# A change to a kernel

A Trainium2 kernel in raw Bass. Each change is traced through the code before it is run; then its result is given, and at the end why.

## The inputs

From the reference program:

~~~python
D_MODEL = 1024
BATCH = 1
SEQ = 256
DEPTH = 4
N_MIXERS = 3
GRID_W = 64
D_FF = 2816
NORM_EPS = 1e-6
HG_HEADS = 8
HG_DK = D_MODEL // HG_HEADS
HG_DV = D_MODEL // HG_HEADS
HG_CHUNK = 16
NA_HEADS = 16
NA_HEAD_DIM = D_MODEL // NA_HEADS
NA_WIN_R = 8
NA_WIN_C = 16
MLA_HEADS = 16
MLA_Q_LORA = 768
MLA_KV_LORA = 256
MLA_NOPE = 64
MLA_ROPE = 32
MLA_V = 64
ROPE_THETA = 10000.0
Q_BLOCK = 128
N_A = (DEPTH + 2) // 3
N_B = (DEPTH + 1) // 3
N_C = DEPTH // 3
NEG_INF = -1e30
DEPTH_2 = 2
N_A_2 = DEPTH_2 // 2
N_B_2 = DEPTH_2 - N_A_2
LRU_WIDTH = D_MODEL
LRU_HEADS = 8
LRU_BLOCK = LRU_WIDTH // LRU_HEADS
LRU_CONV = 4
LRU_C = 8.0
N_HEADS = 8
HEAD_DIM = D_MODEL // N_HEADS
D_FF_2 = 3 * D_MODEL
FFN_CONV = 3
DN_ALPHA = (2 * DEPTH_2) ** 0.25
DN_BETA = (8 * DEPTH_2) ** -0.25
LN_EPS = 1e-5
_drawn_inputs = setup_inputs
def setup_inputs(seed=0):
    out = dict(first_inputs(seed))
    for name, value in second_inputs(seed + 1).items():
        if name != "x":
            out[name + "_2"] = value
    return out
def setup_inputs(seed=0):
    import zlib
    import numpy as np
    out = dict(_drawn_inputs(seed))
    spreads = {}
    factors = {'ffn2_norm': 3.065,
     'hg_g_norm': 2.95,
     'na_q_norm': 8.0,
     'na_k_norm': 8.0,
     'mla_q_a_norm': 8.0,
     'mla_kv_a_norm': 8.0,
     'mla_q_norm': 8.0,
     'mla_k_norm': 8.0,
     'lru_b_in_2': 6.131,
     'lru_conv_b_2': 6.204,
     'lru_b_gates_2': 34.857,
     'lru_b_out_2': 64.0,
     'ffn_conv_b_2': 8.0,
     'ln_g_2': 2.708,
     'ln_b_2': 6.14}
    for name, (base, spread) in spreads.items():
        noise = np.random.default_rng([zlib.crc32(name.encode()), seed]).standard_normal(out[name].shape)
        drawn = base * np.exp(spread * noise) if base else spread * noise
        out[name] = __import__('jax').numpy.asarray(drawn.astype(out[name].dtype))
    for name, factor in factors.items():
        out[name] = (out[name] * factor).astype(out[name].dtype)
    return out
~~~

## The kernel

This version passes the check below. Parts that the changes do not touch are left out, as marked.

~~~python
# ... lines 1 to 4 stand in the diff
from concourse import mybir
F32 = mybir.dt.float32
F32R = mybir.dt.float32r
I32 = mybir.dt.int32
ALU = mybir.AluOpType
ACT = mybir.ActivationFunctionType
AX = mybir.AxisListType
P = 128
T = 256
TT = T // P
D = 1024
KD = D // P
RAW, SPLIT = 6, 7
HALF = 1024
NORM_EPS = 1e-6
LN_EPS = 1e-5
ALPHA = (2 * 2) ** 0.25
FF_CHUNKS = 2816 // 256
PARAMETERS_AT, SET_UP_AT = 3, 4
CF_CHUNKS = 3072 // 256
HG_PAIRS = 4
HG_PARTS = (1, 2, 0, 3, 4)
S_BANKS = (0, 1, 6)
A_BANKS = (0, 1, 6, 7)
MS_BANKS = (4, 4, 0, 2)
HALVES_LAST = (0, 0, 1, 1, 2, 2, 3, 4, 5)
LEVELS = 8
SCORES = LEVELS + 1
HALVES_AHEAD = 4
Z_MIN = -43.0
NA_H, NA_D, GRID_W, NA_RUN = 16, 64, 64, 6 * 31 + 64
NA_ROWS, NA_COLS = 15, 31
MLA_H, MLA_QK, MLA_NOPE, MLA_ROPE, MLA_V = 16, 96, 64, 32, 64
ST_H, ST_N = 8, 3 * P
LRU_H = 8
def sublayers():
    out, hg = [], 0
    for layer in range(4):
        out.append(("ffn", 2 * layer, layer))
        if layer % 3 == 0:
            out.append(("hg", hg, layer))
            hg += 1
        else:
            out.append(("na" if layer == 1 else "mla", 0, layer))
        out.append(("ffn", 2 * layer + 1, layer))
    return out + [("lru", 0, 0), ("cffn", 0, 0), ("stick", 0, 1), ("cffn", 1, 1)]
AS_FLOAT32 = {"lru": range(4, 5)}
TILES = {"ffn": 3 * FF_CHUNKS, "hg": 5 * HG_PAIRS + 4, "na": 16, "mla": 19, "lru": 13,
         "cffn": 3 * CF_CHUNKS, "stick": 16}
class Const:
    IDENT, ONES, HALVES, DUP, ROT, Q_ROPE, K_COS, K_SIN, COLS, CAUSAL, RUNS, END = (
        0, 128, 256, 384, 448, 512, 768, 1024, 1280, 1344, 1472, 1856)
class Par:
    FFN1, MIX, FFN2 = 0, 32, 64
    LB, GN, QA, KVA = 96, 128, 130, 136
    LIN_B, LCONV_W, LCONV_B, LGATE_B, LA = 138, 154, 186, 194, 210
    CW, CB = 218, 218 + 288
    END = 218 + 288 + 96
    GROUPS = [(0, 32), (32, 106), (138, 80), (218, 96), (314, 96), (410, 96), (506, 96)]
class Chain:
    def __init__(self, eng, sem):
        self.eng, self.sem, self.n, self.add = eng, sem, 0, None
    def __call__(self, ins, wait=True):
        self.n += 1
        ins.then_inc(self.sem, 1)
        if wait:
            self.eng.wait_ge(self.sem, self.n if self.add is None else self.n + self.add)
    def loop(self, i, per):
        self.add, self.start, self.per = i * per, self.n, per
    def end(self, rounds):
        assert self.n - self.start == self.per, (self.n - self.start, self.per)
        self.n += self.per * (rounds - 1)
        self.add = None
def build(nc, A, out, subs=None):
    subs = subs if subs is not None else sublayers()
    NS = len(subs)
    base, t = [], 0
    for kind, _, _ in subs:
        base.append(t)
        t += TILES[kind]
# ... lines 85 to 90 left out
        order = [(t, h) for t in range(t0, t1) for h in range(2)]
# ... lines 92 to 101 left out
    pos = {u: i for i, u in enumerate(units)}
# ... lines 103 to 106 left out
    nth = {u: n for n, u in enumerate(split_units)}
    def split_units_of(s):
        return [u for u in units_of(s) if u in nth]
    def units_to(n):
        return max(pos[(n - 1, 0)], pos[(n - 1, 1)]) + 1
    with ExitStack() as ctx:
# ... lines 113 to 116 left out
        ring = sb("ring", [P, RAW, HALF])
# ... lines 118 to 124 left out
        level_mask = sb("level_mask", [P, LEVELS, P], I32)
        par = sb("par", [P, Par.END])
# ... lines 127 to 129 left out
        na_gain = sb("na_gain", [P, 2])
        mla_gain = sb("mla_gain", [P, 3])
# ... lines 132 to 149 left out
        class Carve:
            def __init__(self, at=0):
                self.at = at
            def __call__(self, *shape):
# ... lines 154 to 159 left out
                elif len(shape) == 3:
                    v = v.rearrange("p (a b c) -> p a b c", a=shape[0], b=shape[1])
                elif len(shape) == 4:
                    v = v.rearrange("p (a b c d) -> p a b c d", a=shape[0], b=shape[1], c=shape[2])
                return v
        raw_in = [sem(f"raw_in{s}") for s in range(RAW)]
        hi_done, lo_done, unit_done = sem("hi_done"), sem("lo_done"), sem("unit_done")
        ident_in, gains_in, mask_in = sem("ident_in"), sem("gains_in"), sem("mask_in")
        x_in = [sem(f"x_in{n}") for n in range(2)]
        const_in, par_in, na_in, ln_in, brow_in, stored = (
            sem("const_in"), sem("par_in"), sem("na_in"), sem("ln_in"), sem("brow_in"), sem("stored"))
# ... lines 171 to 178 left out
        y_part = sem("y_part")
        gate_scaled, z_read, p_mean = sem("gate_scaled"), sem("z_read"), sem("p_mean")
        ln_stats, ln_rstd = sem("ln_stats"), sem("ln_rstd")
        gate_act, conv_ready = sem("gate_act"), sem("conv_ready")
        hidden, hidden_high, hidden_ready = sem("hidden"), sem("hidden_high"), sem("hidden_ready")
        q_saved, z_clamped, sig_ready, f_ready, prod_ready, o_split = (
            sem("q_saved"), sem("z_clamped"), sem("sig_ready"), sem("f_ready"), sem("prod_ready"), sem("o_split"))
        v_saved, g_saved, g_clamped, g_sig, sg_ready = (
            sem("v_saved"), sem("g_saved"), sem("g_clamped"), sem("g_sig"), sem("sg_ready"))
        k_doubled, q_doubled, dk_ready = sem("k_doubled"), sem("q_doubled"), sem("dk_ready")
        k_made, q_made, a_psum, a_plain, a_masked = (
            sem("k_made"), sem("q_made"), sem("a_psum"), sem("a_plain"), sem("a_masked"))
        o_psum, sq_ready, ms_psum, rs_ready, o_ready = (
            sem("o_psum"), sem("sq_ready"), sem("ms_psum"), sem("rs_ready"), sem("o_ready"))
        p_sq, p_ms, p_rs, p_out, p_v = sem("p_sq"), sem("p_ms"), sem("p_rs"), sem("p_out"), sem("p_v")
        s_psum, s_biased, s_max, s_exp, s_prob, s_turned, s_turned_sb, s_out, s_saved = (
            sem("s_psum"), sem("s_biased"), sem("s_max"), sem("s_exp"), sem("s_prob"), sem("s_turned"),
            sem("s_turned_sb"), sem("s_out"), sem("s_saved"))
        c_high, c_sq, c_ms, c_split = sem("c_high"), sem("c_sq"), sem("c_ms"), sem("c_split")
        u_row, u_cols, u_copied, c_root = sem("u_row"), sem("u_cols"), sem("u_copied"), sem("c_root")
        rope_var, rope_scale, rope_sq, rope_ms, k_eps = (
            sem("rope_var"), sem("rope_scale"), sem("rope_sq"), sem("rope_ms"), sem("k_eps"))
        rope_scaled, rope_turned, rope_key, rope_spread = (
            sem("rope_scaled"), sem("rope_turned"), sem("rope_key"), sem("rope_spread"))
        kn_sq, kn_saved, kn_ms, kn_mean, kn_rs, k_fin, mv_saved = (
            sem("kn_sq"), sem("kn_saved"), sem("kn_ms"), sem("kn_mean"), sem("kn_rs"), sem("k_fin"), sem("mv_saved"))
        q_sq, q_fin, q_ms, q_mean, q_root = sem("q_sq"), sem("q_fin"), sem("q_ms"), sem("q_mean"), sem("q_root")
        s_inv = sem("s_inv")
        o_high, s_high, l_high = sem("o_high"), sem("s_high"), sem("l_high")
        kd_ready = sem("kd_ready")
        conv_raw = sem("conv_raw")
        l_tap = sem("l_tap")
        l_y, l_x, l_conv, l_gates, l_sig, l_a, l_mid, l_root, l_out, l_in = (
            sem("l_y"), sem("l_x"), sem("l_conv"), sem("l_gates"), sem("l_sig"), sem("l_a"), sem("l_mid"),
            sem("l_root"), sem("l_out"), sem("l_in"))
        t_l, t_sfx, t_w = sem("t_l"), sem("t_sfx"), sem("t_w")
        wc = Carve()
        ff_silu, ff_hid = wc(2, 512), wc(2, 512)
        cf_raw = wc(2, 2, 2, 2 + T)
        cf_out = wc(2, 2, 2, T)
        cf_gelu = wc(2, 512)
        wc = Carve()
        hg_q, hg_kq, hg_prod, hg_dk = wc(2, 512), wc(2, 4, 512), wc(1024), wc(2, 512)
        hg_v, hg_g, hg_kd = wc(2, TT, 256), wc(2, 512), wc(512)
        hg_z, hg_gz = wc(2, 512), wc(1, 512)
        hg_A = wc(2, 2, 4, P)
        hg_o = wc(4, 512)
        hg_sq, hg_rs = (xn[:, c:c + 1, 0:512] for c in range(2))
        par_rows = work[:, 12000:12000 + 7 * P].rearrange("p (g n) -> p g n", g=7)
        NA_R0 = WORK - NA_H * NA_RUN
        na_R = work[:, NA_R0:].rearrange("p (h n) -> p h n", h=NA_H)
        wc = Carve()
        na_q, na_k, na_v = wc(8, T), wc(8, T), wc(TT, D)
        na_p = wc(4, TT, T)
        na_pT = work[:, wc.at:wc.at + 4 * TT * T].rearrange("p (a b c) -> p a b c", a=4, b=TT)
        na_sq, na_rs = wc(2, 512), wc(2, 512)
        at_s, na_b = (xn[:, c, :].rearrange("p (a b t) -> p a b t", a=2, b=TT) for c in range(2))
        na_e, na_e2 = wc(T), wc(T)
        assert wc.at <= NA_R0
        wc = Carve()
        ml_q, ml_k, ml_v = wc(16, T), wc(16, T), wc(TT, D)
        ml_pT = work[:, wc.at:wc.at + 4 * TT * T].rearrange("p (a b c) -> p a b c", a=4, b=TT)
        ml_ksq = wc(4, 512)
        ml_ks, ml_var, ml_w = wc(2, 512), wc(1, 512), wc(1, 512)
        ml_u, ml_e, ml_rope, ml_gq = wc(2, T), wc(T), wc(T), wc(T)
        ml_r2 = ml_w[:, 0, 0:T]
        ml_w0, ml_kr = ml_w[:, 0, T:2 * T], ml_var[:, 0, 0:T]
        ml_turn, ml_turn2 = ml_ks[:, 0, 0:T], ml_ks[:, 0, T:2 * T]
        ml_krsq = ml_ks[:, 1, 0:T]
        ml_sq = xn[:, 0, :].rearrange("p (a b t) -> p a b t", a=2, b=2)
        ml_qsq = xn[:, 1, :].rearrange("p (a n) -> p a n", a=2)
        ml_p = xn[:, :, :].rearrange("p t (a b c) -> p (t a) b c", a=2, b=TT)
        def latents(a, b):
            four = a.rearrange("p c (k t) -> p (c k) t", k=2)
            return [four[:, 2 + k, :] for k in range(2)] + [b[:, k, :] for k in range(4)] + [four[:, k, :] for k in range(2)]
        ml_c_hi, ml_c_lo = latents(hid_hi, lat_hi), latents(hid_lo, lat_lo)
        wc = Carve()
        st_q, st_k, st_v = wc(8, T), wc(8, T), wc(TT, D)
        st_p, st_pT, st_l, st_s = wc(4, ST_N), wc(2, ST_N), wc(2, ST_N), wc(2, ST_N)
        wc = Carve()
# ... lines 259 to 265 stand in the diff
        mla_rq = setup[:, 8:8 + TT * MLA_H].rearrange("p (h t) -> p h t", t=TT)
        spc_ready = sem("spc_ready")
        def norms_before(s):
            return before(s, dict(ffn=1, hg=1, na=1, mla=1))
        def has_norm(s):
            return subs[s][0] in ("ffn", "hg", "na", "mla")
        def gain_at(s):
            kind, idx, layer = subs[s]
            return ((Par.FFN1, Par.FFN2)[idx % 2] if kind == "ffn" else Par.MIX) + KD * layer
        def parts(s):
            if by_tokens(s):
                return [(tt, n) for tt in range(TT) for n in range(2)]
            return [(tt, n) for n in range(2) for tt in range(TT)]
        def entry(s):
            return parts(s - 1 if s else 0)
        def x_count(s, q):
            return 4 * (s - 1) + (2 * (q // 2 + 1) if by_tokens(s - 1) else q + 1)
        def part_bank(tt, n):
            return bank(4 + 2 * tt + n)
        def xT_part(a, tt, n):
            return a[:, 4 * n:4 * n + 4, tt * P:(tt + 1) * P]
        def xg_part(tt, n):
            return xn[:, tt, 512 * n:512 * n + 512].rearrange("p (k t) -> p k t", k=4)
        def facing(Q, l, which, at=0, n=512):
            B = P >> l
            return bass.AP(hg_kq.tensor, hg_kq[:, Q % 2, 2 * which, at:at + 1].offset,
                           [list(hg_kq.ap[0]), [2 * B, n // (2 * B)], [512 + B, 2], [1, B]])
        def block_products(l):
            B = P >> l
            return hg_z.rearrange("p a b -> p (a b)") if B == 1 else hg_prod[:, 1024 - 2048 // B:1024 - 1024 // B]
        def other_block(l, which):
            B = P >> l
            m, a = 512 // B, block_products(l)
            at, half = ((1, m - 1), (m + 1, -m - 1))[which]
            return bass.AP(a.tensor, a[:, at:at + 1].offset, [list(a.ap[0]), [2, m // 2], [half, 2], [0, B]])
        def a_stat(c, h):
            return stat[:, 8 * c + 2 * (h % 4):8 * c + 2 * (h % 4) + 2]
        def pair_of(a, j):
            return a[:, j, :].rearrange("p (k t) -> p k t", k=2)
        def backwards(a):
            return a.rearrange("p k (tt t) -> p (k tt) t", t=P)[:, :, ::-1]
        def r_wide(m, np_=P):
            return r_row[0:np_, :].unsqueeze(1).broadcast_to([np_, m, T])
        def before(s, counts):
            return sum(counts.get(k, 0) for k, _, _ in subs[:s])
        def heads_before(s):
            return before(s, {"na": NA_H, "mla": MLA_H, "stick": ST_H})
        def units_before(s):
            return before(s, {"na": 8})
        def saves_before(s):
            return before(s, {"na": NA_H // 2, "mla": MLA_H // 2, "stick": ST_H})
        def vs_before(s):
            return before(s, {"na": 8, "stick": 12})
        def raw(u, size=HALF):
            return ring[:, pos[u] % RAW, 0:size]
        def raw_use(u):
            return raw_in[pos[u] % RAW], 16 * (pos[u] // RAW + 1)
        def split_of(u):
            return w_hi[:, nth[u] % SPLIT, :], w_lo[:, nth[u] % SPLIT, :]
        def pieces(u, a):
            if u[0] not in mla_part:
                return [(a[:, :], raw(u))]
            kind, n = mla_part[u[0]]
            r = raw(u, n)
            if kind == "rope":
                return [(a[:, 0:n], r)]
            if kind == "kv":
                return [(a.rearrange("p (s g c) -> p g s c", s=2, c=64), r.rearrange("p (g s c) -> p g s c", s=2, c=64))]
            o, r = a[:, 0:768].rearrange("p (g c) -> p g c", c=P), r.rearrange("p (g c) -> p g c", c=MLA_QK)
            swapped = r[:, :, MLA_NOPE:].rearrange("p g (a c) -> p g a c", a=2)[:, :, ::-1, :]
            return [(o[:, :, 0:MLA_QK], r), (o[:, :, MLA_QK:].rearrange("p g (a c) -> p g a c", a=2), swapped)]
        def raw_rows(t, n, w):
            return [raw((t, h), n // 2 * w).rearrange("p (k n) -> p k n", k=n // 2)[:, k, :]
                    for h in range(2) for k in range(n // 2)]
        def f_src(w, c0, n):
            return w[:, c0:c0 + n].rearrange("(k p) n -> p k n", p=P)
        def t_src(w, r0):
            return w[r0:r0 + 256, :].rearrange("(k p) n -> p k n", p=P)
        def ffn_tiles(gu, down, chunks, F):
            for j in range(chunks + 1):
                if j < chunks:
                    yield f_src(gu, j * 256, 256), 8, 256
                    yield f_src(gu, F + j * 256, 256), 8, 256
                if j:
                    yield t_src(down, 256 * (j - 1)), 2, D
        def tiles_of(kind, idx, layer):
            if kind == "hg":
                w = A["hg_w_in"][idx]
                for p_ in range(HG_PAIRS):
                    for part in HG_PARTS:
                        yield f_src(w, part * D + p_ * 256, 256), 8, 256
                o = A["hg_w_out"][idx]
            elif kind == "na":
                w = A["na_w_in"][0]
                for j in range(12):
                    yield f_src(w, j * 256, 256), 8, 256
                o = A["na_w_out"][0]
            elif kind == "mla":
                for j in (3, 0, 1, 2):
                    yield f_src(A["mla_w_in"][0], j * 256, 256), 8, 256
                yield f_src(A["mla_w_in"][0], D, MLA_ROPE), 8, MLA_ROPE
                for j in range(2):
                    yield f_src(A["mla_w_ukv"][0], j * D, D), 2, D
                for j in range(8):
                    yield f_src(A["mla_w_uq"][0], j * 192, 192), 6, 192
                o = A["mla_w_out"][0]
            elif kind == "lru":
                for j in (4, 5, 6, 7, None, 0, 1, 2, 3):
                    if j is None:
                        yield A["lru_w_gates_2"][0].rearrange("n c g -> c n g"), 8, 256
                    else:
                        yield f_src(A["lru_w_in_2"][0], j * 256, 256), 8, 256
                o = A["lru_w_out_2"][0]
            elif kind == "stick":
                for w, j0 in ((A["kv_w_2"], 0), (A["attn_w_q_2"][0], 0), (A["kv_w_2"], 4)):
                    for j in range(j0, j0 + 4):
                        yield f_src(w, j * 256, 256), 8, 256
                o = A["attn_w_out_2"][0]
            for j in range(4):
                yield t_src(o, 256 * j), 2, D
        def prow(n):
            g = next(g for g, (a, m) in enumerate(Par.GROUPS) if a <= n < a + m)
            return g, n - Par.GROUPS[g][0]
        block = ctx.enter_context(nc.Block())
        @block.sync
        def _(sp):
# ... lines 392 to 428 stand in the diff
                if i >= 0 and units[i] in nth:
                    sp.wait_ge(lo_done, nth[units[i]] + 1)
                elif i >= 0:
                    sp.wait_ge(unit_done, i + 1)
                n, w = src.shape[1:]
                sp.dma_start(raw(u, n * w).rearrange("p (k n) -> p k n", k=n), src).then_inc(raw_use(u)[0], 16)
            def by_rows(src, h):
                n = src.shape[1] // 2
                return src[:, n * h:n * (h + 1), :]
            def half_of(src, h):
                return src[:, :, 512 * h:512 * h + 512] if src.shape[2] == D else by_rows(src, h)
            for s in range(NS):
                kind, idx, layer = subs[s]
                if kind == "ffn":
                    n = "12"[idx % 2]
                    tiles = ffn_tiles(A[f"ffn{n}_w_gu"][layer], A[f"ffn{n}_w_down"][layer], FF_CHUNKS, 2816)
                elif kind == "cffn":
                    tiles = ffn_tiles(A["ffn_w_up_2"][idx], A["ffn_w_down_2"][idx], CF_CHUNKS, 3072)
                else:
                    tiles = tiles_of(kind, idx, layer)
                src = {base[s] + j: a for j, (a, _, _) in enumerate(tiles)}
                for t, h in units_of(s):
                    load((t, h), by_rows(src[t], h) if t in as_float32 else half_of(src[t], h))
                    if pos[(t, h)] == 0:
                        load_x(1)
# ... lines 454 to 461 stand in the diff
            sp.wait_ge(stored, 16 * TT)
        @block.gpsimd
        def _(pool):
            step = Chain(pool, pool_step)
            for n, v in enumerate((NORM_EPS, 1.0, -0.5)):
                pool.memset(cols[:, n:n + 1], v).then_inc(consts_made, 1)
            def inv_root(ss, mean, eps, done):
                step(pool.tensor_scalar(ss, ss, mean, eps, ALU.mult, ALU.add))
                pool.tensor_tensor(ss, ss, c_half, ALU.pow).then_inc(done, 1)
            def load_bias():
                rpb = A["na_rpb"]
                for h in range(2):
                    src = bass.AP(rpb.tensor, rpb.offset + (3 + h) * NA_COLS + 15 - (GRID_W - 1),
                                  [[1, GRID_W], [NA_ROWS * NA_COLS, NA_H], [1, NA_RUN]])
                    pool.dma_start(na_R[64 * h:64 * h + 64, :, :], src).then_inc(na_in, 16)
            pool.wait_ge(consts_made, 3)
            n_ln = 0
            na_at = [s for s in range(NS) if subs[s][0] == "na"]
            for s in range(NS):
                kind, idx, layer = subs[s]
                if na_at and s == max(na_at[0] - 1, 0):
                    if s:
                        pool.wait_ge(x_ready, 4 * s)
                    load_bias()
                if has_norm(s):
                    pool.wait_ge(ss_ready, 4 * (norms_before(s) + 1))
                    r = stat[:, 4:6]
                    step(pool.tensor_tensor(r, stat[:, 0:2], stat[:, 2:4], ALU.add))
                    step(pool.tensor_scalar(r, r, 1.0 / D, NORM_EPS, ALU.mult, ALU.add))
                    step(pool.tensor_tensor(r, r, c_half.broadcast_to([P, TT]), ALU.pow))
                    for tt in range(TT):
                        pool.tensor_scalar(diag[:, tt, :], ident, stat[:, 4 + tt:5 + tt], None, ALU.mult)\
                            .then_inc(diag_ready, 1)
                if kind == "lru":
                    pool.wait_ge(x_ready, 4 * s)
                    pool.dma_start(brow, A["lru_b_out_2"]).then_inc(brow_in, 16)
                    for n in range(LRU_H):
                        pool.wait_ge(l_sig, 2 * n + 1)
                        pool.tensor_tensor(lr_g[:, n, 0, :], lr_g[:, n, 0, :], lr_c[:, n, :], ALU.mult)\
                            .then_inc(l_in, 1)
                if kind == "na":
                    pool.wait_ge(na_in, 32)
                    pool.wait_ge(p_out, units_before(s) + 1)
                    m = cst[:, Const.COLS:Const.CAUSAL].unsqueeze(1).broadcast_to([P, 4, GRID_W])
                    for h in range(NA_H):
                        if h >= 2:
                            pool.wait_ge(s_max, heads_before(s) + h - 1)
                        for tt in range(TT):
                            a = NA_COLS * (3 - 2 * tt)
                            R = bass.AP(na_R.tensor, na_R[:, h, a:a + 1].offset,
                                        [list(na_R.ap[0]), [NA_COLS, 4], [1, GRID_W]])
                            pool.tensor_tensor(na_b[:, h % 2, tt, :].rearrange("p (r c) -> p r c", r=4), R, m,
                                               ALU.add).then_inc(s_biased, 1)
                if kind == "mla":
                    pool.wait_ge(u_copied, 1)
                    pool.tensor_tensor(mla_u[:, 0, :], mla_u[:, 0, :], c_half.broadcast_to([P, TT]), ALU.pow)\
                        .then_inc(c_root, 1)
                    pool.wait_ge(c_root, 1)
                    pool.wait_ge(rope_key, 1)
                    for m in range(4):
                        pool.tensor_copy(ml_k[MLA_NOPE:P, 4 * m:4 * m + 4, :],
                                         ml_rope[MLA_NOPE:P, :].unsqueeze(1).broadcast_to([64, 4, T]))\
                            .then_inc(rope_spread, 1)
                    pool.wait_ge(rope_spread, 4)
                    for i in range(8):
                        pool.wait_ge(q_mean, i + 1)
                        r = mla_rq[:, 2 * i:2 * i + 2, :].rearrange("p h t -> p (h t)")
                        pool.tensor_tensor(r, r, c_half.broadcast_to([P, 4]), ALU.pow).then_inc(q_root, 1)
                if kind in ("lru", "cffn", "stick"):
                    if s:
                        pool.wait_ge(x_ready, 4 * s)
                    row = {"lru": 0, "stick": 2}.get(kind, 1 + 2 * idx)
                    for c, name in enumerate(("ln_g_2", "ln_b_2")):
                        a = A[name]
                        pool.dma_start(xn[:, c, :], bass.AP(a.tensor, a.offset + row * D, [[0, P], [1, D]]))\
                            .then_inc(ln_in, 16)
                    for tt in range(TT):
                        n_ln += 1
                        pool.wait_ge(ln_stats, n_ln)
                        inv_root(stat[:, 32 + 2 * tt + 1:32 + 2 * tt + 2], 1.0, LN_EPS, ln_rstd)
        @block.tensor
        def _(pe):
# ... lines 544 to 608 left out
            def last_by_tokens(tiles, ready):
                for tt in range(TT):
                    for i, a in enumerate(tiles):
# ... lines 612 to 630 left out
            def enter(s, o):
# ... lines 632 to 639 left out
                if s == 0:
# ... lines 641 to 646 left out
                    for _ in range(8):
# ... lines 648 to 723 left out
            def hgrn(s, idx):
# ... lines 725 to 738 left out
                def score(p_, i):
# ... lines 740 to 746 left out
                    elif i == 1:
# ... lines 748 to 760 left out
                    for hh in range(2):
                        for st in range(2):
# ... lines 763 to 765 left out
                            elif l == 0:
# ... lines 767 to 785 left out
                def squares_summed(p_):
# ... lines 787 to 790 left out
                    elif p_ + 1 < HG_PAIRS:
# ... lines 792 to 889 left out
            def mla(s):
# ... lines 891 to 917 left out
                def rope_turn():
# ... lines 919 to 922 left out
                    for c, m in enumerate((Const.DUP, Const.ROT)):
# ... lines 924 to 926 left out
                def kv_unit(m):
# ... lines 928 to 932 left out
                    elif m == 0:
# ... lines 934 to 1090 left out
            def turn_parameters(groups, b):
                for g in groups:
                    m = Par.GROUPS[g][1]
                    pe.transpose(bank(b + g // 4)[:, (g % 4) * P:(g % 4) * P + m], par_rows[0:m, g, :],
                                 ident[0:m, 0:m]).then_inc(par_turned, 1)
            def first_parameters():
                pe.wait_ge(par_in, 16 * PAR_LOADS)
                turn_parameters(range(1, 7), 0)
            pe.wait_ge(ident_in, 16)
            for s in range(NS):
# ... lines 1101 to 1103 left out
                elif kind == "cffn":
                    ffn(s, CF_CHUNKS)
                elif kind == "hg":
# ... lines 1107 to 1110 left out
        def _(act):
            step = Chain(act, act_step)
            nxt = [0]
            def high(u):
                n = nth[u]
                act.wait_ge(*raw_use(u))
                if n >= SPLIT:
                    act.wait_ge(unit_done, pos[split_units[n - SPLIT]] + 1)
# ... lines 1119 to 1140 left out
            def high_part(s, q):
                tt, n = entry(s)[q]
                if has_norm(s):
                    act.wait_ge(xg_ready, 4 * norms_before(s) + q + 1)
                    src = xg_part(tt, n)
                else:
                    act.wait_ge(xT_psum, 4 * s + q + 1)
                    src = part_bank(tt, n).rearrange("p (k t) -> p k t", k=4)
                act.activation(xT_part(xT_hi, tt, n), src, ACT.Copy).then_inc(xT_high, 1)
# ... lines 1150 to 1207 left out
            def hgrn(s, idx):
# ... lines 1209 to 1221 left out
                def z_sigmoid(Q, part):
# ... lines 1223 to 1225 left out
                    elif part == 1:
# ... lines 1227 to 1232 left out
                def keep(p_, i):
# ... lines 1234 to 1240 left out
                    elif l == 1:
# ... lines 1242 to 1279 left out
                for p_ in range(HG_PAIRS):
                    Q, last = Q0 + p_, p_ == HG_PAIRS - 1
                    for i in range(SCORES):
# ... lines 1283 to 1296 left out
                        if not last:
                            if 4 <= i < 7:
                                z_sigmoid(Q + 1, i - 4)
                            elif i == 7:
                                one_minus(Q + 1)
                            elif i == LEVELS:
# ... lines 1303 to 1311 left out
            def softmax_exps(s, src, scale_of, at_p):
                def exps(h):
                    act.wait_ge(s_max, heads_before(s) + h + 1)
                    for tt in range(TT):
                        act.activation(at_p[:, h % 4, tt, :], src(h, tt), ACT.Exp, scale=scale_of(h, tt),
# ... lines 1317 to 1375 left out
            def mla(s):
                t0 = base[s]
                def latent(j):
                    act.wait_ge(unit_done, units_to(t0 + j + 1))
                    for c in range(2):
                        k = (6, 0, 2, 4)[j] + c
                        act.activation(ml_c_hi[k], bank(j)[:, c * T:(c + 1) * T], ACT.Copy,
                                       scale=col(Par.QA + k)).then_inc(c_high, 1)
# ... lines 1384 to 1387 left out
                def key_unit(m):
                    act.wait_ge(unit_done, pos[(t0 + 5 + m // 2, m % 2)] + 1)
# ... lines 1390 to 1445 left out
            def lru(s):
                t0 = base[s]
                def save_x(j):
                    act.wait_ge(unit_done, units_to(t0 + j + 1))
                    for k in range(2 * j, 2 * j + 2):
                        act.activation(lr_x[:, k, 3:3 + T], bank(j)[:, (k % 2) * T:(k % 2 + 1) * T], ACT.Identity,
                                       bias=col(Par.LIN_B + 8 + k)).then_inc(l_x, 1)
                    for k in range(2 * j, 2 * j + 2):
                        act.wait_ge(l_x, k + 1)
                        act.activation(lr_c[:, k, :], lr_x[:, k, 3:3 + T], ACT.Identity,
                                       scale=col(Par.LCONV_W + 24 + k), bias=col(Par.LCONV_B + k)).then_inc(l_tap, 1)
                def save_y(j):
                    act.wait_ge(unit_done, units_to(t0 + 6 + j))
                    for k in range(2 * j, 2 * j + 2):
                        act.activation(lr_y[:, k, :], bank(j)[:, (k % 2) * T:(k % 2 + 1) * T], ACT.Gelu_apprx_tanh,
                                       bias=col(Par.LIN_B + k)).then_inc(l_y, 1)
                def sigmoids(h):
                    for n in range(4 * h, 4 * h + 4):
                        if n % 4 == 3:
                            act.wait_ge(unit_done, pos[(t0 + 4, h)] + 1)
                        else:
                            act.wait_ge(l_gates, 3 * h + n % 4 + 1)
                        for c in range(2):
                            act.activation(lr_g[:, n, c, :], bank(4 + n % 4)[:, c * T:(c + 1) * T], ACT.Sigmoid,
                                           bias=col(Par.LGATE_B + 2 * n + c)).then_inc(l_sig, 1)
# ... lines 1471 to 1492 left out
            def stick(s):
# ... lines 1494 to 1508 left out
                for j in range(12):
# ... lines 1510 to 1515 left out
                    elif j < 8:
# ... lines 1517 to 1529 left out
            act.dma_start(par_rows[0:32, 0, :], A["ffn1_norm"].rearrange("l (k p) -> (l k) p", p=P)).then_inc(gains_in, 16)
            act.dma_start(cst[:, 0:Const.ONES], A["const_f"][:, 0:Const.ONES]).then_inc(ident_in, 16)
            act.preload_act_table_set("silu_and_others")
            act.wait_ge(consts_made, 3)
            def set_up():
                act.wait_ge(lb_ready, 4)
                act.activation(lb_e, lb_e, ACT.Exp).then_inc(act_setup, 1)
                step(act.activation(sp_t, par[:, Par.LA:Par.LA + 8], ACT.Abs))
# ... lines 1538 to 1563 left out
        def _(dve):
            step = Chain(dve, dve_step)
            nxt = [0]
            def low(u):
                dve.wait_ge(hi_done, nth[u] + 1)
                hi, lo = (pieces(u, a) for a in split_of(u))
                for (h, r), (l, _) in zip(hi, lo):
# ... lines 1571 to 1580 left out
            def split_out(k, n, src, high, done):
                hi, lo = xT_hi[:, k:k + n, :], xT_lo[:, k:k + n, :]
                if len(src.shape) == 2:
                    src = src.rearrange("p (a b) -> p a b", a=n)
                elif src.shape[1] != n:
                    hi, lo = backwards(hi), backwards(lo)
                dve.tensor_copy(hi, src).then_inc(high[0], 1)
                dve.wait_ge(*high)
                dve.tensor_tensor(lo, src, hi.bitcast(F32),
# ... lines 1590 to 1597 left out
            def low_part(s, q):
                tt, n = entry(s)[q]
                dve.wait_ge(xT_high, 4 * s + q + 1)
                src = xg_part(tt, n) if has_norm(s) else part_bank(tt, n).rearrange("p (k t) -> p k t", k=4)
                dve.tensor_tensor(xT_part(xT_lo, tt, n), src, xT_part(xT_hi, tt, n).bitcast(F32), ALU.subtract)\
# ... lines 1603 to 1609 left out
            def add_part(s, q, c):
# ... lines 1611 to 1613 left out
                else:
                    dve.wait_ge(unit_done, pos[(end[s] - 1, n)] + 1)
# ... lines 1616 to 1649 left out
            def ffn(s):
# ... lines 1651 to 1654 left out
                for j in range(FF_CHUNKS):
# ... lines 1656 to 1669 left out
                    if s == 0 and j == SET_UP_AT:
                        dve.wait_ge(mask_in, 16)
                        set_up()
            def cffn(s, idx):
                n0, c0 = before(s, {"ffn": FF_CHUNKS, "cffn": CF_CHUNKS}), before(s, {"cffn": CF_CHUNKS})
                step(dve.memset(cf_raw[:, :, :, :, 0:2].rearrange("p a b c t -> p (a b c) t"), 0.0))
                for j in range(CF_CHUNKS):
                    h, g = j % 2, base[s] + 3 * j - (j > 0)
                    def w(tap, gu, f):
                        return col(2 * j + Par.CW + (3 * idx + tap) * 48 + 24 * gu + f)
                    def b(gu, f):
                        return col(2 * j + Par.CB + idx * 48 + 24 * gu + f)
# ... lines 1682 to 1684 left out
                    for n, (gu, f) in enumerate(four):
                        step(dve.tensor_scalar(cf_out[:, h, gu, f, :], cf_raw[:, h, gu, f, 2:2 + T], w(2, gu, f),
                                               b(gu, f), ALU.mult, ALU.add), wait=n == 3)
                    for n, (gu, f) in enumerate(four):
# ... lines 1689 to 1691 left out
                    for n, (gu, f) in enumerate(four):
# ... lines 1693 to 1702 left out
            def hgrn(s, idx):
# ... lines 1704 to 1768 left out
                def keep(p_, i):
# ... lines 1770 to 1775 left out
                    m = level_mask[:, l - 1, :].unsqueeze(1).unsqueeze(1).broadcast_to([P, 2, 2, P])
                    dve.copy_predicated(hg_A[:, Q % 2, :, 0:4:3, :], m, o).then_inc(a_masked, 1)
                def normed(p_):
# ... lines 1779 to 1781 left out
                    step(dve.scalar_tensor_tensor(o, bank(3 if p_ == HG_PAIRS - 1 else 7), col(Par.GN + idx),
# ... lines 1783 to 1806 left out
                for p_ in range(HG_PAIRS):
                    Q, last = Q0 + p_, p_ == HG_PAIRS - 1
                    for i in range(SCORES):
# ... lines 1810 to 1817 left out
                        elif i == 2:
# ... lines 1819 to 1825 left out
                        if not last:
# ... lines 1827 to 1829 left out
                            elif i == 6:
                                save_q(p_ + 1)
                            elif i == 7:
                                bounded(p_ + 1)
                                start_queries(p_ + 1)
                            elif i == LEVELS:
# ... lines 1836 to 1866 left out
            def scores_max(h, src):
                dve.tensor_reduce(a_stat(1, h), src, AX.X, ALU.max, negate=True).then_inc(s_max, 1)
# ... lines 1869 to 1873 left out
            def na(s):
# ... lines 1875 to 1877 left out
                for i in range(8):
# ... lines 1879 to 1891 left out
                    dve.scalar_tensor_tensor(o, z, na_gain[:, i // 4:i // 4 + 1], rs, ALU.mult, ALU.mult)\
# ... lines 1893 to 1906 left out
            def mla(s):
                t0 = base[s]
                def latent(j):
                    dve.wait_ge(c_high, 2 * (j + 1))
                    dve.wait_ge(c_sq, j + 1)
                    for c in range(2):
                        k = (6, 0, 2, 4)[j] + c
                        dve.scalar_tensor_tensor(ml_c_lo[k], bank(j)[:, c * T:(c + 1) * T], col(Par.QA + k),
# ... lines 1915 to 1932 left out
                def key_unit(m):
                    dve.wait_ge(kn_sq, m + 1)
                    for g in range(2):
                        a = slice(64 * g, 64 * g + 64)
                        ins = dve.tensor_scalar(ml_k[0:64, 4 * m + g:4 * m + 4:2, :],
                                                bank(m % 2)[a, :].rearrange("p (g t) -> p g t", g=2),
                                                mla_gain[a, 1:2], None, ALU.mult)
# ... lines 1940 to 1969 left out
                step(dve.tensor_scalar(ml_gq, cst[:, Const.Q_ROPE:Const.K_COS], mla_gain[:, 0:1], MLA_QK ** -0.5,
# ... lines 1971 to 1987 left out
                dve.scalar_tensor_tensor(ml_kr[a, :], bank(7)[a, 0:T], mla_gain[a, 2:3], ml_w0[a, :], ALU.mult, ALU.mult)\
# ... lines 1989 to 2032 left out
            def lru(s):
                step(dve.memset(lr_x[:, :, 0:3], 0.0))
                for k in range(KD):
# ... lines 2036 to 2038 left out
                    for tap in (2, 1, 0):
                        ins = dve.scalar_tensor_tensor(o, lr_x[:, k, tap:tap + T], col(Par.LCONV_W + 8 * tap + k),
# ... lines 2041 to 2117 left out
            def save_parameters(groups, b):
                dve.wait_ge(par_turned, groups[-1] + 1)
                for g in groups:
                    a, m = Par.GROUPS[g]
# ... lines 2122 to 2124 left out
            def set_up():
                L = [par[:, Par.LB + 8 * l:Par.LB + 8 * l + 8] for l in range(4)]
# ... lines 2127 to 2148 left out
                step(dve.tensor_scalar(m, par[:, Par.LA:Par.LA + 8], -1.0, 0.0, ALU.mult, ALU.max))
# ... lines 2150 to 2175 left out
def constants():
# ... lines 2177 to 2210 left out
    return {"const_f": f, "const_i": m}
_INS = ["x", "ffn1_norm", "ffn1_w_gu", "ffn1_w_down", "mix_norm", "ffn2_norm", "ffn2_w_gu", "ffn2_w_down",
        "hg_lb_logits", "hg_w_in", "hg_g_norm", "hg_w_out", "na_w_in", "na_q_norm", "na_k_norm", "na_rpb",
        "na_w_out", "mla_w_in", "mla_q_a_norm", "mla_w_uq", "mla_kv_a_norm", "mla_w_ukv", "mla_q_norm",
        "mla_k_norm", "mla_w_out", "lru_w_in_2", "lru_b_in_2", "lru_conv_w_2", "lru_conv_b_2", "lru_w_gates_2",
        "lru_b_gates_2", "lru_a_param_2", "lru_w_out_2", "lru_b_out_2", "kv_w_2", "attn_w_q_2", "attn_w_out_2",
        "ffn_w_up_2", "ffn_conv_w_2", "ffn_conv_b_2", "ffn_w_down_2", "ln_g_2", "ln_b_2"]
def kernel(**inputs):
    import concourse.bacc as bacc
    from concourse.bass_utils import run_bass_kernel_spmd
# ... lines 2221 to 2229 left out
~~~

## The check

Each version is built for the chip and then run in the instruction-level simulator with its race detector on. The run must end, and the outputs must be finite and agree with the reference within bounds. A version can fail by a data race, a semaphore race, a deadlock, NaN or inf, wrong values, a read of memory that it has not written, or a refusal by the build. The simulator fills memory that was never written with NaN and refuses most reads of bytes that still belong to an earlier tile.

## Change 1, to the kernel above

~~~diff
--- before.py
+++ after.py
@@ -1,4 +1,3 @@
-import itertools
 from contextlib import ExitStack
 import concourse.bass as bass
 import numpy as np
@@ -259,7 +258,7 @@
         lr_y, lr_x, lr_c = wc(KD, T), wc(KD, 3 + T), wc(KD, T)
         lr_g, lr_a = wc(KD, 2, T), wc(KD, T)
         brow = work[0:1, wc.at:wc.at + D]
-        PAR_LOADS, PAR_LOADS_EACH = 25, 3
+        PAR_LOADS = 25
         setup = sb("setup", [P, 48])
         lb_e, sp_t = setup[:, 8:40], setup[:, 40:48]
         mla_u = setup[:, 0:2 * TT].rearrange("p (c t) -> p c t", t=TT)
@@ -392,37 +391,37 @@
             def load_x(n):
                 a = slice(512 * n, 512 * n + 512)
                 sp.dma_start(x[:, :, a], A["x"][0][:, a].rearrange("(t p) n -> p t n", p=P)).then_inc(x_in[n], 16)
-            def rows(n, src, count):
-                g, r = prow(n)
-                sp.dma_start(par_rows[r:r + count, g, :], src).then_inc(par_in, 16)
             def load_constants():
                 sp.dma_start(cst[:, Const.ONES:], A["const_f"][:, Const.ONES:]).then_inc(const_in, 16)
-            def parameter_loads():
-                for n, name in ((Par.MIX, "mix_norm"), (Par.FFN2, "ffn2_norm")):
-                    yield rows(n, A[name].rearrange("l (k p) -> (l k) p", p=P), 32)
-                yield rows(Par.LB, A["hg_lb_logits"].rearrange("l (k p) -> (l k) p", p=P), 32)
-                yield rows(Par.GN, A["hg_g_norm"], 2)
-                yield rows(Par.QA, A["mla_q_a_norm"].rearrange("l (k p) -> (l k) p", p=P), 6)
-                yield rows(Par.KVA, A["mla_kv_a_norm"].rearrange("l (k p) -> (l k) p", p=P), 2)
-                yield rows(Par.LIN_B, A["lru_b_in_2"].rearrange("l (k p) -> (l k) p", p=P), 16)
-                yield rows(Par.LCONV_W, A["lru_conv_w_2"][0].rearrange("l (k p) -> (l k) p", p=P), 32)
-                yield rows(Par.LCONV_B, A["lru_conv_b_2"].rearrange("l (k p) -> (l k) p", p=P), 8)
-                yield rows(Par.LGATE_B, A["lru_b_gates_2"][0].rearrange("n (k p) -> (n k) p", p=P), 16)
-                yield rows(Par.LA, A["lru_a_param_2"].rearrange("l (k p) -> (l k) p", p=P), 8)
-                cw = A["ffn_conv_w_2"].rearrange("l c (k p) -> (l c k) p", p=P)
-                for g in range(3):
-                    yield rows(Par.CW + 96 * g, cw[96 * g:96 * g + 96, :], 96)
-                yield rows(Par.CB, A["ffn_conv_b_2"].rearrange("l (k p) -> (l k) p", p=P), 96)
-                for c, name in enumerate(("na_q_norm", "na_k_norm")):
-                    for h in range(2):
-                        yield sp.dma_start(na_gain[64 * h:64 * h + 64, c:c + 1],
-                                           A[name].rearrange("a d -> d a")).then_inc(par_in, 16)
-                for c, r, a, n in ((0, 0, 0, 96), (0, 96, 80, 16), (0, 112, 64, 16),
-                                   (1, 0, 0, 64), (1, 64, 0, 64), (2, 0, 64, 32)):
-                    g = A["mla_k_norm" if c else "mla_q_norm"].rearrange("a d -> d a")
-                    yield sp.dma_start(mla_gain[r:r + n, c:c + 1], g[a:a + n, :]).then_inc(par_in, 16)
-                yield sp.dma_start(level_mask[:, :, :], A["const_i"].rearrange("l p n -> p l n")).then_inc(mask_in, 16)
-            later = parameter_loads()
+            def by_columns(a, pattern="l (k p) -> (l k) p"):
+                return a.rearrange(pattern, p=P)
+            cw = by_columns(A["ffn_conv_w_2"], "l c (k p) -> (l c k) p")
+            table = [(Par.MIX, by_columns(A["mix_norm"]), 32), (Par.FFN2, by_columns(A["ffn2_norm"]), 32),
+                     (Par.LB, by_columns(A["hg_lb_logits"]), 32), (Par.GN, A["hg_g_norm"], 2),
+                     (Par.QA, by_columns(A["mla_q_a_norm"]), 6), (Par.KVA, by_columns(A["mla_kv_a_norm"]), 2),
+                     (Par.LIN_B, by_columns(A["lru_b_in_2"]), 16),
+                     (Par.LCONV_W, by_columns(A["lru_conv_w_2"][0]), 32), (Par.LCONV_B, by_columns(A["lru_conv_b_2"]), 8),
+                     (Par.LGATE_B, by_columns(A["lru_b_gates_2"][0], "n (k p) -> (n k) p"), 16),
+                     (Par.LA, by_columns(A["lru_a_param_2"]), 8)]
+            table += [(Par.CW + 96 * g, cw[96 * g:96 * g + 96, :], 96) for g in range(3)]
+            table += [(Par.CB, by_columns(A["ffn_conv_b_2"]), 96)]
+            def load_parameters(i):
+                for n, src, count in table[3 * i:3 * i + 3]:
+                    g, r = prow(n)
+                    sp.dma_start(par_rows[r:r + count, g, :], src).then_inc(par_in, 16)
+                if i == 5:
+                    for c, name in enumerate(("na_q_norm", "na_k_norm")):
+                        for h in range(2):
+                            sp.dma_start(na_gain[64 * h:64 * h + 64, c:c + 1],
+                                         A[name].rearrange("a d -> d a")).then_inc(par_in, 16)
+                elif i == 6:
+                    for c, r, a, n in ((0, 0, 0, 96), (0, 96, 80, 16), (0, 112, 64, 16),
+                                       (1, 0, 0, 64), (1, 64, 0, 64), (2, 0, 64, 32)):
+                        g = A["mla_k_norm" if c else "mla_q_norm"].rearrange("a d -> d a")
+                        sp.dma_start(mla_gain[r:r + n, c:c + 1], g[a:a + n, :]).then_inc(par_in, 16)
+                elif i == 7:
+                    sp.dma_start(level_mask[:, :, :], A["const_i"].rearrange("l p n -> p l n")).then_inc(mask_in, 16)
+            load_x(0)
             load_x(0)
             def load(u, src):
                 i = pos[u] - RAW
@@ -454,8 +453,7 @@
                     elif pos[(t, h)] == RAW - 1:
                         load_constants()
                     elif pos[(t, h)] >= RAW:
-                        for _ in itertools.islice(later, PAR_LOADS_EACH):
-                            pass
+                        load_parameters(pos[(t, h)] - RAW)
             for tt in range(TT):
                 sp.wait_ge(x_ready, 4 * NS - 2 * (TT - 1 - tt))
                 sp.dma_start(out[0][tt * P:(tt + 1) * P, :], x[:, tt, :]).then_inc(stored, 16)
~~~

### Trace

1. Hunks in order.
 - Hunk 1 drops `import itertools`.
 - Hunk 2 turns `PAR_LOADS, PAR_LOADS_EACH = 25, 3` into `PAR_LOADS = 25`.
 - Hunk 3 removes `rows`, the generator `parameter_loads()` and `later`. It adds `by_columns`, `cw`, `table` and `load_parameters(i)`, which touch `par_rows`, `na_gain`, `mla_gain`, `level_mask`, `par_in` and `mask_in`. It also adds a line `load_x(0)` in front of the context line `load_x(0)`, which touches `x` and `x_in[0]`.
 - Hunk 4 replaces the `itertools.islice` loop by `load_parameters(pos[(t, h)] - RAW)`.

2. Names removed. The printed uses of `itertools`, `later` and `PAR_LOADS_EACH` are the islice loop and the definitions, and both go. `PAR_LOADS` is still read by `pe.wait_ge(par_in, 16 * PAR_LOADS)`, and it is still defined. Lines left out could hold another use, but none is shown. Nothing fails here on the printed text.

3. Do the loads still number 25? `table` has 11 entries (MIX, FFN2, LB, GN, QA, KVA, LIN_B, LCONV_W, LCONV_B, LGATE_B, LA), plus 3 for CW, plus 1 for CB, which makes 15. The slice `table[3 * i:3 * i + 3]` gives:
 - i = 0: entries 0 to 2.
 - i = 2: entries 6 to 8 (LIN_B, LCONV_W, LCONV_B).
 - i = 4: entries 12 to 14 (two CW pieces and CB).
 - i = 5 and beyond: an empty slice.
 At i = 5 four `na_gain` loads follow, and at i = 6 six `mla_gain` loads. 15 + 4 + 6 = 25, so `par_in` ends at 400, which is the value that `first_parameters` waits for. The count closes.

4. Rows and destinations. `prow(218)` gives group 3, row 0; `prow(314)` gives group 4; `prow(410)` group 5; `prow(506)` group 6, each with 96 rows. `prow(138)` is group 2, row 0; LCONV_W at 154 is row 16, LCONV_B at 186 row 48, LGATE_B at 194 row 56, LA at 210 row 72 for 8 rows, ending at 80. LB at 96 is group 1 row 64; GN at 128 row 96, QA at 130 row 98, KVA at 136 row 104, ending at 106. All rows match `Par.GROUPS`, and no two entries overlap. The sources keep their old patterns: `by_columns` uses "l (k p) -> (l k) p" by default, and LGATE_B and `cw` pass their own.

5. Could the later position of a load cause a deadlock? Formerly three items went out per unit, so items 15 to 25 went out at i = 5 to 8: the last gain at index 24 and the mask at index 25, both at i = 8. Now the last gain goes out at i = 6 and the mask at i = 7. Both are one or two units earlier, so a waiter on `par_in` 400 or `mask_in` 16 is served no later than before. Each i occurs once, because `pos` gives each unit one position. Beyond i = 7 `load_parameters` does nothing. No deadlock comes from this.

6. Is issuing those DMAs earlier safe for their destinations? `par_rows`, `na_gain`, `mla_gain` and `level_mask` are written by disjoint DMAs. `par_rows` sits in `work` at column 12000. The first 15 table loads go out at i = 0 to 4 as before. The gains and the mask have buffers of their own (`sb("level_mask", ...)`, `sb("na_gain", ...)`). No new overlap appears.

7. Now the added call. The text after the hunk reads:
 `load_x(0)`
 `load_x(0)`
 Both lines stand at the level of the SP body, after `load_parameters`, so both run. Is the second perhaps the call for the other half? No: the other half is `load_x(1)`, issued under `if pos[(t, h)] == 0:`, and both calls here pass n = 0. With n = 0, `a = slice(0, 512)`, and each call issues
 `sp.dma_start(x[:, :, a], ...).then_inc(x_in[n], 16)`
 with destination `x[:, :, 0:512]`, 128 partitions by 2 by 512 float32, and semaphore `x_in[0]`.

8. Is anything between the two? `load_x` has no wait inside, and no `sp.wait_ge` stands between the calls. They sit on the same SP queue. Does the queue order their writes? The Trainium skill, in its DMA page, says that two DMAs through the same engine are not ordered: a later descriptor may complete while an earlier one has only finished reading, and nothing orders DMAs across the 16 engines; the only order an author has is the completion semaphore. No wait on `x_in[0]` is made before the second DMA. So two writes of the same 512 KiB of `x` are unordered. That the bytes are equal does not order them.

9. What does the semaphore do? `x_in[0]` now rises to 32 instead of 16. The diff changes no waiter, and the passing code issued one load per half, so its readers need 16 for the first half (the exact wait stands in lines left out). The same DMA page warns that two DMAs in flight on one semaphore can reach 16 by a mixture of their increments. So a consumer can pass the wait with either DMA partly landed, and the second DMA may still be writing `x[:, :, 0:512]` while a consumer reads it. That is both a semaphore ambiguity and a further data conflict. It happens after the consumer's wait, later than the write-against-write pair.

10. Remaining places. Hunk 4's call passes a non-negative i because of `elif pos[(t, h)] >= RAW`. The final loop with `stored` is untouched. No operand is new in kind: the DMAs are plain SP copies of float32 or int32 as before, with no SBUF growth. Nothing here is refused.

11. Weighing. The table rewrite closes on counts, rows and timing. The doubled `load_x(0)` does not close. Its two writes to the same `x` bytes are unordered on every schedule, and they are the first pair met, before any reader has waited. The semaphore race on `x_in[0]` is the near alternative, since a wait for 16 can be met by either DMA. Values would be the same in a lucky run, so the failure is a reported race and not a numerical one. Forecast: a data race between the two loads of the first half of `x`.

Verdict before the run: it fails with a data race (chance of passing: 5 in 100).

### Result

The version failed with a data race.

~~~text
RaceCondition: Single-core race (core 0)
WRITE(x) without proper synchronization with prior op WRITE(x) that updates x_in0 to 16, but this WRITE only waited on x_in0 >= 0. Both are SDMA packets (numbered per (queue, engine) ring, over the whole run, in the order their producers registered them): prior is packets on HWDGE queue of SP (qSPDynamicHW) engines 0,1,2,3,4,5,6,7,8,9,10,11,12,13,14,15 (#0 on engine 0); current is packets on HWDGE queue of SP (qSPDynamicHW) engines 0,1,2,3,4,5,6,7,8,9,10,11,12,13,14,15 (#1 on engine 0): same ring (engine 0), but no packet from #0 up to (not including) #1 carries DMB or WB, and a bit on the lat [cut]
Prior Instruction I-52 :  SP DMACopy out=[dt.float32@x_set:[[2048, 128], [1024, 2], [1, 512]]] in=[dt.float32@in_x_set:[[1024, 128], [131072, 2], [1, 512]]] queue=qSPDynamicHW mode=Copy oob_is_err=True cce_op=AluOpType.bypass single_packet=False ant_dge_precooked=True  update:S[x_in0]+=16
Current Instruction I-53 :  SP DMACopy out=[dt.float32@x_set:[[2048, 128], [1024, 2], [1, 512]]] in=[dt.float32@in_x_set:[[1024, 128], [131072, 2], [1, 512]]] queue=qSPDynamicHW mode=Copy oob_is_err=True cce_op=AluOpType.bypass single_packet=False ant_dge_precooked=True  update:S[x_in0]+=16
~~~

## Trying a fix

Steps 7 and 8 found this fault: the message's I-52 and I-53 are the two identical `load_x(0)` copies, #0 and #1 on the SP ring, and the current write "only waited on x_in0 >= 0". The repair tried here issues the first half once.

~~~diff
--- before.py
+++ after.py
@@ -422,5 +422,4 @@
                 elif i == 7:
                     sp.dma_start(level_mask[:, :, :], A["const_i"].rearrange("l p n -> p l n")).then_inc(mask_in, 16)
-            load_x(0)
             load_x(0)
             def load(u, src):
~~~

With one `load_x(0)` there is one write of `x[:, :, 0:512]` and `x_in[0]` ends at 16 again, so the pair in the message is gone. The table rewrite stays. Its risk is a wrong row or count that the early race hid, but 15 + 4 + 6 gives the 25 loads behind `PAR_LOADS`, and the rows match `Par.GROUPS`. The mask has its own semaphore. A pass is very likely. Chance of passing: 95 in 100.

The patched version passed the check.

The pass confirms that one `load_x(0)` ends the race and that the rewritten table loads hold under this check; the patched version was not run on a chip. The patch cures the fault: the second write is gone, not merely ordered. It gives up nothing of the rewrite, since the removed line loaded no parameters, and the printed code shows no other place to mend.

## Why change 1 failed

The rule that decides is in the message (same ring, and no packet from #0 up to, but not including, #1 carries DMB or WB) and in the DMA page of the Trainium skill: one queue does not order two DMAs' writes, only the completion semaphore does. Before the change a single `load_x(0)` stood there, so these bytes had one load and needed no wait between loads.

On a chip the two writes carry equal bytes, so their mutual order cannot change `x`. But both add to `x_in0`, and the DMA page reports that two DMAs sharing a semaphore let a wait for 16 pass before the first has fully landed. Whether a reader is hit depends on its wait, which is left out; not run.

The trace in hindsight. Steps 7 and 8 decided it, and both hold. Recounted: 15 table entries, 4 and 6 gain loads give 25 and 400; 128 × 2 × 512 × 4 bytes is 512 KiB; `x_in0` would end at 32 in the failing version; the mask goes out at i = 7, formerly i = 8.

Step 9's reader rests on left-out lines, so its second fault remains likely and was not shown by a run; the patched version has one load of the first half and lacks it. The result settles that equal bytes do not excuse the pair.

To carry over. When a block of DMA loads is rewritten, check that no kept load is now also issued by an added line, next to it or elsewhere. A DMA that writes or reads bytes which an earlier DMA wrote must be ordered after that DMA's completion, most simply by a wait of its own engine for the full count or through another engine that waited; sharing a queue does not order it.
